# A change to a kernel

A Trainium2 kernel in Tile. Each change is traced through the code before it is run; then its result is given, and at the end why.

## The inputs

From the reference program:

~~~python
D_MODEL = 1024
BATCH = 1
SEQ = 512
DEPTH = 2
D_PLE = 256
D_LRU = 3 * D_MODEL // 4
D_RET = 3 * D_MODEL // 4
D_SGU = D_MODEL // 2
D_MIX = D_LRU + D_RET + D_SGU
LRU_BLOCKS = 8
LRU_BLOCK_DIM = D_LRU // LRU_BLOCKS
CONV_WIDTH = 4
LRU_C = 8.0
RET_HEADS = 6
RET_HEAD_DIM = D_RET // RET_HEADS
RET_CHUNK = 128
ROPE_BASE = 10000.0
SGU_GROUPS = 4
SGU_GROUP_DIM = D_SGU // SGU_GROUPS
SGU_CHUNK = 128
D_IN = 2 * D_LRU + 4 * D_RET + 3 * D_SGU
EPS = 1e-6
kernel_name = "hymba_lru_retention_sgu_trunk"
_first_inputs = setup_inputs
_narrow_inputs = setup_inputs
~~~

The reference program's inputs, by name, type and shape:

~~~text
x: float32 [1, 512, 1024]
p: float32 [2, 1, 512, 256]
positions: int32 [1, 512]
mix_norm: float32 [2, 1024]
w_in: float32 [2, 1024, 6144]
lru_conv_w: float32 [2, 4, 768]
lru_conv_b: float32 [2, 768]
lru_w_a: float32 [2, 8, 96, 96]
lru_b_a: float32 [2, 768]
lru_w_x: float32 [2, 8, 96, 96]
lru_b_x: float32 [2, 768]
lru_lambda: float32 [2, 768]
ret_norm: float32 [2, 768]
sgu_ln_g: float32 [2, 512]
sgu_ln_b: float32 [2, 512]
sgu_w_s: float32 [2, 4, 128, 128]
sgu_b_s: float32 [2, 4, 128]
w_out: float32 [2, 2048, 1024]
ple_norm: float32 [2, 1024]
w_ple_gate: float32 [2, 1024, 1024]
w_ple_proj: float32 [2, 256, 1024]
final_norm: float32 [1024]
~~~

## The kernel

This version passes the check below.

~~~python
from collections import deque
from contextlib import ExitStack
import numpy as np
import concourse.bass as bass
import concourse.tile as tile
from concourse import mybir
from concourse._compat import with_exitstack
F32 = mybir.dt.float32
F32R = mybir.dt.float32r
I32 = mybir.dt.int32
AF = mybir.ActivationFunctionType
ALU = mybir.AluOpType
P = 128
DM, S, DEPTH = 1024, 512, 2
KD = DM // P
NH, DH = 6, 128
D_LRU, D_RET, D_SGU = 768, 768, 512
RET_DECAY = 1.0 - 2.0 ** (-5.0 - np.arange(6))
CHUNK_DECAY = [float(x) for x in RET_DECAY**128]
OFF = {"xl": 0, "gl": 768, "q": 1536, "k": 2304, "v": 3072, "gr": 3840, "u": 4608, "vs": 5120, "gs": 5632}
EPS = 1e-6
LB, NB = 96, 8
LRU_GROUPS = [(0, 1), (2, 3), (4, 5), (6, 7)]
FAST = (("W11", "x11", "X"), ("W21", "x12", "Z"), ("Ta", "u1", "Y"), ("Tc", "v2", "X"), ("Tb", "v3", "X"), ("W22", "u4", "Y"), ("Td", "x22", "X"))
FIRST = ("W11", "W21", "Ta")
RSQRT_MAGIC = 1597463007.0
ROUND = 12582912.0
V_MIX, V_PLE, V_FIN, V_CW, V_CB, V_BA, V_BX, V_LAM, V_RN = 0, 16, 32, 40, 88, 100, 116, 132, 148
V_LG, V_LB, NVEC = 160, 168, 176
LOOK = 4
WARM = 11
def plan():
    out = []
    for l in range(DEPTH):
        out += [(l, "in", OFF["xl"] + P * f, 1024) for f in range(6)]
        out += [(l, "fast", (name, c), 1024) for name, _, _ in FAST for c in range(2)]
        lg = [(l, "lg", g, 2 * LB * len(LRU_GROUPS[g])) for g in range(4)]
        for c in range(4):
            if c % 2 == 1:
                out += [lg[c // 2]]
            out += [(l, "in", OFF["u"] + P * c, 1024), (l, "in", OFF["gs"] + P * c, 1024)]
        out += [(l, "osg", 0, 1024), (l, "osg", 1, 1024), lg[2], (l, "osg", 2, 1024), (l, "osg", 3, 1024), lg[3]]
        for h in range(NH):
            if h == 4:
                out += [(l, "inv", (OFF["v"] + P * h, kh), 1024) for kh in range(2)]
            out += [(l, "in", OFF[n] + P * h, 1024) for n in ("k", "q", "gr")]
        out += [(l, "in", OFF["gl"] + P * f, 1024) for f in range(6)]
        for f in range(0, 8, 2):
            out += [(l, "oret", f, 768), (l, "oret", f + 1, 768), (l, "olru", f, 768), (l, "olru", f + 1, 768)]
        out += [(l, "p", 0, 1024)]
        for f in range(8):
            out += [(l, "gate", P * f, 1024)]
            if f % 4 == 0:
                out += [(l, "pp", f // 4, 1024)]
    return out
def blocks_of(chunk):
    l, kind, idx, n = chunk
    if kind != "fast":
        return [chunk]
    return [(l, "quad", (q, idx[1]), n) for q in {"Ta": ("W12",), "Tc": ("W22",), "Tb": ("W12", "W22"), "Td": ("W21",)}.get(idx[0], idx[:1])]
def stored():
    return list(dict.fromkeys(b for chunk in plan() for b in blocks_of(chunk)))
def rows(chunk):
    return LB if chunk[1] == "lg" else P
SLOTS = [
    {"y": range(0, 16), "uy": range(16, 32), "v": range(36, 40), "vs": range(32, 36), "xc": range(16, 20), "sgu": range(22, 30), "v45": (30, 31),
     "ret": list(range(22, 30)) + list(range(32, 36)), "lru": list(range(36, 40)) + list(range(16, 22)) + [30, 31], "p": range(32, 36)},
    {"y": range(16, 32), "uy": range(0, 16), "v": range(36, 40), "vs": range(32, 36), "xc": range(0, 4), "sgu": range(6, 14), "v45": (14, 15),
     "ret": list(range(6, 14)) + list(range(32, 36)), "lru": list(range(36, 40)) + list(range(0, 6)) + [14, 15], "p": range(0, 4)},
    {"y": range(0, 0)},
]
@with_exitstack
def trunk(ctx, tc, a):
    nc = tc.nc
    cp = ctx.enter_context(tc.tile_pool(name="cp", bufs=1))
    wp = ctx.enter_context(tc.tile_pool(name="wp", bufs=4))
    tp = ctx.enter_context(tc.tile_pool(name="tp", bufs=2))
    ps = ctx.enter_context(tc.tile_pool(name="ps", bufs=4, space=bass.MemoryType.PSUM))
    V, SC, G, T = nc.vector, nc.scalar, nc.gpsimd, nc.tensor
    def f32(t):
        return t.bitcast(F32)
    def slot_tiles(slots, name):
        return [cp.tile([P, S], F32, tag=f"a{s}", name=f"{name}{i}") for i, s in enumerate(slots)]
    def act_tiles(slots, name):
        t = [cp.tile([P, S], F32R, tag=f"a{s}", name=f"{name}{i}") for i, s in enumerate(slots)]
        return list(zip(t[0::2], t[1::2]))
    chunks = plan()
    at, offs = 0, {}
    for b in stored():
        offs[b] = at
        at += rows(b) * b[3]
    st = {"raw": 0, "cv": 0, "use": 0}
    raws, ready, sums = {}, {}, {}
    def halves(i, n):
        return [slice(0, n // 2), slice(n // 2, n)] if i < 2 else [slice(0, n)]
    def source(b):
        return a["wall"][offs[b] : offs[b] + rows(b) * b[3]].rearrange("(p c) -> p c", p=rows(b))
    def after(i):
        l, kind, idx, n = chunks[i]
        before = {"Ta": "W11", "Tc": "Ta", "Td": "Tc"}.get(idx[0]) if kind == "fast" else None
        return chunks.index((l, kind, (before, idx[1]), n)) if before else -1
    def emit_raw():
        i = st["raw"]
        l, kind, idx, n = chunks[i]
        m = rows(chunks[i])
        running = kind == "fast" and idx[0] in ("W11", "Ta", "Tc", "Td")
        if after(i) >= 0:
            r = sums[idx[1]]
        elif running:
            r = sums[idx[1]] = wp.tile([P, 1024], F32, tag="rawq", name=f"rawq{i}", bufs=2)
        else:
            r = wp.tile([P, 1024], F32, tag="raw", name=f"raw{i}")
        for k, b in enumerate(blocks_of(chunks[i])):
            if k or after(i) >= 0:
                G.dma_start(out=r, in_=source(b), accum_op=ALU.add)
            else:
                for c in halves(i, n):
                    nc.sync.dma_start(out=r[:m, c], in_=source(b)[:, c])
        raws[i] = r
        st["raw"] += 1
    def emit_cv():
        i = st["cv"]
        l, kind, idx, n = chunks[i]
        r = raws.pop(i)
        if kind == "p":
            x = act_tiles(SLOTS[l]["p"], f"p{l}_")
            for k in range(2):
                SC.copy(x[k][0], r[:, S * k : S * k + S])
                V.tensor_sub(x[k][1], r[:, S * k : S * k + S], f32(x[k][0]))
            ready[i] = x
        else:
            hi = wp.tile([P, 1024], F32R, tag="whi", name=f"whi{i}")
            lo = wp.tile([P, 1024], F32R, tag="wlo", name=f"wlo{i}")
            m = rows(chunks[i])
            for c in halves(i, n):
                if i < 2:
                    V.tensor_copy(hi[:m, c], r[:m, c])
                else:
                    SC.copy(hi[:m, c], r[:m, c])
                if kind == "in" and idx < OFF["gl"] and i > 3:
                    SC.activation(lo[:m, c], r[:m, c], AF.Copy, scale=-1.0)
                    G.dma_start(out=lo[:m, c], in_=source(chunks[i])[:, c], accum_op=ALU.add)
                else:
                    V.tensor_sub(lo[:m, c], r[:m, c], f32(hi[:m, c]))
            ready[i] = (hi, lo)
        st["cv"] += 1
    def prefetch(upto):
        while st["cv"] < min(upto, len(chunks)):
            while st["raw"] < min(st["cv"] + 3, len(chunks)) and after(st["raw"]) < st["cv"]:
                emit_raw()
            emit_cv()
    def take(l, kind, idx):
        i = st["use"]
        assert chunks[i][:3] == (l, kind, idx), (chunks[i], l, kind, idx)
        prefetch(i + 1)
        st["use"] += 1
        return ready.pop(i)
    bg = deque()
    side = []
    def step(pe, evict=None, look=LOOK, n_bg=3, pre=None):
        prefetch(st["use"] + look)
        pe()
        for e in side:
            e[0] -= 1
        while side and side[0][0] <= 0:
            side.pop(0)[1]()
        for _ in range(min(n_bg, len(bg))):
            bg.popleft()()
        if pre:
            pre()
        if evict:
            evict()
    def drain():
        while bg:
            bg.popleft()()
    def mm3(out, wh, wl, xh, xl, first, last, more=False):
        T.matmul(out, wh, xh, start=first, stop=False, skip_group_check=more)
        T.matmul(out, wh, xl, start=False, stop=False, skip_group_check=more)
        T.matmul(out, wl, xh, start=False, stop=last, skip_group_check=more)
    def bank(tag="mm", bufs=4, shape=(P, S), name="acc"):
        return ps.tile(list(shape), F32, tag=tag, name=name, bufs=bufs)
    cst = cp.tile([P, 4], F32, name="cst")
    V.memset(cst[:, 0:1], float(np.float32(np.pi / 2)))
    V.memset(cst[:, 1:2], 1e-34)
    SC.activation(cst[:, 2:3], cst[:, 0:1], AF.Square)
    vec = cp.tile([P, NVEC], F32, name="vec")
    nc.scalar.dma_start(out=vec, in_=a["vecs"])
    hT = cp.tile([P, KD, S], F32, name="hT")
    for d in range(KD):
        nc.sync.dma_start(out=hT[:, d, :], in_=a["xT"][:, d, :])
        if d < 2:
            emit_raw()
    spt = tp.tile([P, S], F32, tag="r0", name="spt")
    lam, *sp_tmp = [spt[:, 2 * NB * i : 2 * NB * i + 2 * NB] for i in range(5)]
    nc.sync.dma_start(out=lam, in_=a["vecs"][:, V_LAM : V_LAM + 2 * NB])
    ident = cp.tile([P, P], F32, name="ident")
    nc.sync.dma_start(out=ident, in_=a["ident"])
    inv = cp.tile([P, 2], F32, name="inv")
    nc.sync.dma_start(out=inv, in_=a["rope_c"])
    retc = cp.tile([P, 3 * NH], F32, name="retc")
    nc.sync.dma_start(out=retc, in_=a["ret_c"])
    cosT = cp.tile([P, S], F32, name="cosT")
    sinT = cp.tile([P, S], F32, name="sinT")
    posi = cosT.bitcast(I32)
    nc.sync.dma_start(out=posi, in_=a["positions"].partition_broadcast(P))
    ones = cp.tile([P, P], F32, name="ones")
    V.memset(ones, 1.0)
    mask = cp.tile([P, P], F32, name="mask")
    G.affine_select(mask, ones, pattern=[[1, P]], compare_op=ALU.is_ge, fill=0.0, base=0, channel_multiplier=-1)
    onesr = cp.tile([P, P], F32R, name="onesr")
    V.tensor_copy(onesr, ones)
    warm = bank("o", 1, name="warm")
    for _ in range(WARM):
        T.matmul(warm[:, :P], ones, ones, start=True, stop=True)
    def ret_c(i, h):
        return retc[:, NH * i + h : NH * i + h + 1]
    def col(base, i):
        return vec[:, base + i : base + i + 1]
    def rsqrt(v, n):
        y = tp.tile([P, n], F32, tag="rs_y", name="rs_y", bufs=4)
        t = tp.tile([P, n], F32, tag="rs_t", name="rs_t", bufs=4)
        V.tensor_scalar(y.bitcast(I32), v.bitcast(I32), -0.5, RSQRT_MAGIC, op0=ALU.mult, op1=ALU.add)
        for _ in range(3):
            V.tensor_mul(t, y, y)
            V.scalar_tensor_tensor(t, t, -0.5, v, op0=ALU.mult, op1=ALU.mult)
            V.scalar_tensor_tensor(y, t, 1.5, y, op0=ALU.add, op1=ALU.mult)
        return y
    nrm = {}
    def norm_tile(d, wbase, x):
        h = hT[:, d, :]
        if x is not None:
            SC.activation(x[d][0], h, AF.Copy, scale=col(wbase, d))
            V.scalar_tensor_tensor(x[d][1], h, col(wbase, d), f32(x[d][0]), op0=ALU.mult, op1=ALU.subtract)
        norm_square(d, slice(0, S))
    def norm_square(d, c):
        n = c.stop - c.start
        sq = tp.tile([P, S], F32, tag="sq", name=f"sq{d}")
        SC.activation(sq[:, :n], hT[:, d, c], AF.Square)
        if d == 0:
            nrm["acc"] = tp.tile([P, S], F32, tag="m2", name="nacc")
            nrm["sq0"] = sq
        elif d == 1:
            V.tensor_add(nrm["acc"], nrm["sq0"], sq)
        else:
            if n < S and d == KD - 1:
                nrm["last"] = sq
            else:
                (V if d == KD - 1 else G).tensor_add(nrm["acc"][:, c], nrm["acc"][:, c], sq[:, :n])
    def norm_stat(t0=0, nt=4, diag=True):
        v = tp.tile([P, nt], F32, tag="nv", name="nv")
        if diag:
            pst = bank("st", 1, (P, 4), name="nst")
            for t in range(nt):
                T.matmul(pst[:, t : t + 1], nrm["acc"][:, P * (t0 + t) : P * (t0 + t) + P], ones[:, 0:1], start=True, stop=True)
            V.tensor_scalar(v, pst, 1.0 / DM, EPS, op0=ALU.mult, op1=ALU.add)
        else:
            pst = [bank(tag, 1, (P, 1), name="nst" + tag) for tag in ("st", "o")]
            for t in range(nt):
                T.matmul(pst[t], nrm["acc"][:, P * (t0 + t) : P * (t0 + t) + P], ones[:, 0:1], start=True, stop=False)
            for t in range(nt):
                T.matmul(pst[t], nrm["last"][:, P * t : P * t + P], ones[:, 0:1], start=False, stop=True)
            for t in range(nt):
                V.tensor_scalar(v[:, t : t + 1], pst[t], 1.0 / DM, EPS, op0=ALU.mult, op1=ALU.add)
        r = rsqrt(v, nt)
        if not diag:
            return r
        rh = tp.tile([P, 4], F32R, tag="rh", name="rh")
        rl = tp.tile([P, 4], F32R, tag="rl", name="rl")
        V.tensor_copy(rh, r)
        V.tensor_sub(rl, r, f32(rh))
        nrm["dg"] = [tp.tile([P, S], F32R, tag=t, name="n" + t, bufs=b) for t, b in (("sgm", 1), ("sq", 2))]
        for x, dg in zip((rh, rl), nrm["dg"]):
            for t in range(4):
                V.tensor_scalar(dg[:, P * t : P * t + P], ident, f32(x)[:, t : t + 1], None, op0=ALU.mult)
        nrm["r"] = r
    def norm_bcast():
        R = bank("st", 1, name="nR")
        T.matmul(R, onesr, nrm["dg"][0], start=True, stop=False)
        T.matmul(R, onesr, nrm["dg"][1], start=False, stop=True)
        nrm["R"] = tp.tile([P, S], F32, tag="R", name="R", bufs=1)
        SC.copy(nrm["R"], R)
        rn = tp.tile([P, 8], F32, tag="rn", name="rn")
        V.tensor_copy(rn[:, 0:4], nrm["r"])
        V.tensor_mul(rn[:, 4:8], nrm["r"], nrm["r"])
        nrm["rn"] = rn
    def feat_steps(l, y, kinds, evicts, look=LOOK, n_bg=3, mid=None):
        accs = []
        def pe():
            ws = [take(l, *k) for k in kinds]
            for _ in kinds:
                accs.append(bank())
            for k in range(KD):
                for acc, (wh, wl) in zip(accs, ws):
                    mm3(acc, wh[:, P * k : P * k + P], wl[:, P * k : P * k + P], *y[k], k == 0, k == KD - 1)
            if mid:
                mid()
        step(pe, lambda: [e(acc) for e, acc in zip(evicts, accs)], look=look, n_bg=n_bg)
    def tok_steps(l, y, off, evict):
        ws = []
        for th in range(2):
            accs = []
            def pe():
                if not ws:
                    ws.extend([take(l, "inv", (off, 0)), take(l, "inv", (off, 1))])
                acc = bank(shape=(P, 2, 256))
                accs.append(acc)
                for j in range(2):
                    t = slice(P * (2 * th + j), P * (2 * th + j) + P)
                    for k in range(KD):
                        wh, wl = ws[k // 4]
                        c = slice(256 * (k % 4), 256 * (k % 4) + 256)
                        mm3(acc[:, j, :], y[k][0][:, t], y[k][1][:, t], wh[:, c], wl[:, c], k == 0, k == KD - 1)
            step(pe, lambda: evict(th, accs[0]), look=LOOK if th == 0 else LOOK - 2)
    def split_to(x, src, e=None):
        SC.copy(x[0], src)
        (e or V).tensor_sub(x[1], src, f32(x[0]))
    def silu_scaled(acc, name):
        x = tp.tile([P, S], F32, tag="sg", name=f"sx{name}", bufs=3)
        V.tensor_mul(x, acc, nrm["R"])
        SC.activation(x, x, AF.Silu)
        return x
    def parts(x, bits, n):
        out = []
        for _ in range(n):
            if x == 0.0:
                break
            e = np.floor(np.log2(x))
            q = 2.0 ** (e - bits + 1)
            h = np.floor(x / q) * q
            out.append(float(h))
            x -= h
        return out
    def rope_tables():
        ang = tp.tile([P, S], F32, tag="m2", name="ang")
        n1 = tp.tile([P, S], F32, tag="r0", name="n1")
        n2 = tp.tile([P, S], F32, tag="r1", name="n2")
        big = 2 * np.pi * 2.0**14
        c1 = parts(big, 9, 5)
        c2 = parts(2 * np.pi, 9, 5)
        tmp = tp.tile([P, S], F32, tag="m2", name="angt")
        p2 = float(np.float32(2 * np.pi))
        def red(n, c, out=ang, x=ang):
            return lambda: V.scalar_tensor_tensor(out, n, -c, x, op0=ALU.mult, op1=ALU.add)
        def first():
            V.tensor_copy(ang, posi)
            V.tensor_scalar(ang, ang, inv[:, 0:1], None, op0=ALU.mult)
        def rnd(n, m, x=ang):
            def f():
                V.tensor_scalar(n, x, float(1.0 / m), ROUND, op0=ALU.mult, op1=ALU.add)
                V.tensor_scalar(n, n, -ROUND, None, op0=ALU.add)
            return f
        def last():
            V.tensor_scalar(ang, ang, float(np.float32(3.1415925)), -float(np.float32(3.1415925)), op0=ALU.min, op1=ALU.max)
            SC.activation(sinT, ang, AF.Sin, scale=inv[:, 1:2])
            SC.activation(n1, ang, AF.Abs)
            SC.activation(cosT, n1, AF.Sin, scale=-1.0, bias=cst[:, 0:1])
        ops = [first, rnd(n1, big), red(n1, c1[0]), red(n1, c1[1])]
        ops += [red(n1, c1[2], out=tmp), red(n1, c1[3], out=tmp, x=tmp), rnd(n2, 2 * np.pi, x=tmp), red(n2, c2[0])]
        ops += [red(n1, c1[2]), red(n2, c2[1]), red(n1, c1[3]), red(n2, c2[2]), red(n1, c1[4]), red(n2, c2[3]), red(n2, c2[4])]
        ops += [rnd(n1, 2 * np.pi), red(n1, p2), red(n1, 2 * np.pi - p2), last]
        return ops
    sp4 = cp.tile([P, 2 * NB], F32, name="sp4")
    spm8 = cp.tile([P, 2 * NB], F32, name="spm8")
    def softplus():
        e, d, s, q = sp_tmp
        V.tensor_scalar(d, lam, -1.0, None, op0=ALU.mult)
        V.tensor_tensor(e, lam, d, op=ALU.max)
        SC.activation(e, e, AF.Exp, scale=-1.0)
        V.tensor_scalar(s, e, 2.0, None, op0=ALU.add)
        V.reciprocal(s, s)
        V.tensor_mul(s, s, e)
        V.tensor_mul(q, s, s)
        V.tensor_scalar(e, q, 1.0 / 17, 1.0 / 15, op0=ALU.mult, op1=ALU.add)
        for k in (13, 11, 9, 7, 5, 3, 1):
            V.tensor_mul(e, e, q)
            V.tensor_scalar(e, e, 1.0 / k, None, op0=ALU.add)
        V.tensor_mul(e, e, s)
        V.tensor_scalar(d, d, 0.0, None, op0=ALU.max)
        V.scalar_tensor_tensor(d, e, 2.0, d, op0=ALU.mult, op1=ALU.add)
        V.tensor_scalar(sp4, d, 4.0, None, op0=ALU.mult)
        V.tensor_scalar(spm8, d, -8.0, None, op0=ALU.mult)
    y = act_tiles(SLOTS[0]["y"], "y0_")
    norm_tile(0, V_MIX, y)
    prefetch(1)
    for d in range(1, KD):
        norm_tile(d, V_MIX, y)
    def norm_finish():
        norm_stat()
        norm_bcast()
    for l in range(DEPTH):
        U = cp.tile([LB, NB, S], F32, tag="U", name="U")
        xc = {}
        def lru_split(g):
            def f():
                for b, x in zip(LRU_GROUPS[g], act_tiles(SLOTS[l]["xc"], f"xc{l}{g}_")):
                    SC.copy(x[0][:LB], U[:, b, :])
                    V.tensor_sub(x[1][:LB], U[:, b, :], f32(x[0])[:LB])
                    xc[b] = x
            return f
        uy = act_tiles(SLOTS[l]["uy"], f"uy{l}_")
        def fast_sums(j):
            z = [tp.tile([P, S], F32, tag="sq", name=f"fz{j}{i}") for i in range(2)]
            e = [tp.tile([P, 2, 256], F32, tag="m2", name=f"fe{j}{i}") for i in range(2)]
            def sums():
                for i in range(2):
                    SC.activation(z[i], hT[:, 2 * j + i, :], AF.Copy, scale=col(V_MIX + 8 * l, 2 * j + i))
                n1, n2 = slice(0, 256), slice(256, 512)
                V.tensor_sub(e[0][:, 0, :], z[0][:, n2], z[1][:, n2])
                V.tensor_sub(e[0][:, 1, :], e[0][:, 0, :], z[0][:, n1])
                V.tensor_sub(e[1][:, 0, :], z[0][:, n1], z[0][:, n2])
                V.tensor_add(e[1][:, 1, :], z[1][:, n1], e[0][:, 1, :])
            def split():
                for i in range(2):
                    split_to(uy[2 * j + i], e[i].rearrange("p a b -> p (a b)"))
            return [sums, split]
        def fast_operand(name, k, t):
            if name[0] == "x":
                x, c = y[2 * k + int(name[2]) - 1], 256 * (int(name[1]) - 1)
            else:
                i = ("u1", "v2", "v3", "u4").index(name)
                x, c = uy[2 * k + i // 2], 256 * (i % 2)
            c = slice(c + P * t, c + P * t + P)
            return x[0][:, c], x[1][:, c]
        def blocks(c):
            at = P * c
            while at < P * c + P:
                b, r = divmod(at, LB)
                n = min(LB - r, P * c + P - at)
                yield b, r, at - P * c, n
                at += n
        def conv(c):
            def f(acc):
                u = tp.tile([P, S], F32, tag="r1", name=f"xcv{c}")
                xs = tp.tile([P, S], F32, tag="sg", name=f"xs{c}", bufs=3)
                V.tensor_mul(xs, acc, nrm["R"])
                SC.activation(u, xs, AF.Identity, scale=col(V_CW, l * 24 + 18 + c), bias=col(V_CB, l * 6 + c))
                for j in range(1, 4):
                    V.scalar_tensor_tensor(u[:, j:], xs[:, : S - j], col(V_CW, l * 24 + 6 * (3 - j) + c), u[:, j:], op0=ALU.mult, op1=ALU.add)
                for b, r, r0, n in blocks(c):
                    nc.scalar.dma_start(out=U[r : r + n, b, :], in_=u[r0 : r0 + n, :])
            return f
        feat_steps(l, y, [("in", 0), ("in", P)], [conv(0), conv(1)], mid=norm_finish)
        bg.extend([f for j in range(4) for f in fast_sums(j)])
        for c in range(2, 6):
            feat_steps(l, y, [("in", P * c)], [conv(c)])
            if l == 0 and c == 2:
                softplus()
        rn = nrm["rn"]
        bs = cp.tile([P, 512], F32, tag="qk", name="bs")
        ws = cp.tile([P, 4, P], F32, tag="qq", name="ws")
        bt = cp.tile([P, 512], F32, tag="qt", name="bt")
        nc.sync.dma_start(out=bs, in_=a["sgu_b_s"][l].partition_broadcast(P))
        nc.sync.dma_start(out=ws, in_=a["wsT"][l])
        G.affine_select(ws, ws, pattern=[[0, 4], [1, P]], compare_op=ALU.is_ge, fill=0.0, base=0, channel_multiplier=-1)
        vs = slot_tiles(SLOTS[l]["vs"], f"vs{l}_")
        v4 = slot_tiles(SLOTS[l]["v"], f"v{l}_")
        bst = tp.tile([P, 4, 2, 6], F32, tag="bst", name="bst", bufs=1)
        mv = tp.tile([P, 4, 2], F32, tag="mv", name="mv", bufs=1)
        def ln_stats(t):
            for c in range(2):
                V.bn_stats(bst[:, t, c, :], vs[t][:, 256 * c : 256 * c + 256])
        banks = {}
        def fast_step(name, xn, at):
            first = name in FIRST
            def pe():
                ws = [take(l, "fast", (name, c)) for c in range(2)]
                if first:
                    banks[at] = [bank() for _ in range(2)]
                for t in range(2):
                    for k in range(4):
                        wh, wl = ws[k // 2]
                        c = slice(512 * (k % 2), 512 * (k % 2) + 512)
                        xh, xl = fast_operand(xn, k, t)
                        mm3(banks[at][t], xh, xl, wh[:, c], wl[:, c], first and k == 0, k == 3, more=not first)
            def ev():
                for t in range(2):
                    acc = banks[at][t]
                    if name == "W11":
                        SC.copy(v4[t], acc)
                    elif name == "W21":
                        V.tensor_add(v4[t], acc, v4[t])
                    elif name == "Tc":
                        SC.copy(vs[t], acc)
                    elif name == "Tb":
                        SC.copy(vs[2 + t], acc)
                        V.tensor_sub(vs[2 + t], banks["Y"][t], vs[2 + t])
                        ln_stats(2 + t)
                    elif name == "W22":
                        V.tensor_sub(vs[t], acc, vs[t])
                        ln_stats(t)
                    elif name == "Td":
                        SC.copy(v4[2 + t], acc)
            step(pe, ev, n_bg=3)
        def ln_apply():
            for t in range(4):
                V.bn_aggr(mv[:, t, :], bst[:, t, :, :])
            vv = tp.tile([P, 4], F32, tag="nv", name="lnv")
            V.tensor_mul(vv, mv[:, :, 1], rn[:, 4:8])
            V.tensor_scalar(vv, vv, EPS, None, op0=ALU.add)
            r = rsqrt(vv, 4)
            V.tensor_mul(r, r, rn[:, 0:4])
            for t in range(4):
                V.tensor_scalar(vs[t], vs[t], mv[:, t, 0:1], r[:, t : t + 1], op0=ALU.subtract, op1=ALU.mult)
        def bias_rows():
            rs = bank("o", 1, name="rs")
            T.matmul(rs, ones, ws.rearrange("p a b -> p (a b)"), start=True, stop=True)
            for c in range(4):
                g = slice(P * c, P * c + P)
                V.scalar_tensor_tensor(bt[:, g], rs[:, g], col(V_LB, 4 * l + c), bs[:, g], op0=ALU.mult, op1=ALU.add)
        def lru_group(g):
            rts, Ts, sTs, wsg = {}, {}, {}, []
            grp = LRU_GROUPS[g]
            def gate_step(gate, b):
                accs = []
                def pe():
                    if not wsg:
                        wsg.extend(take(l, "lg", g))
                    acc = (bank("sc", 2) if gate else bank())[:LB]
                    accs.append(acc)
                    c = LB * (gate * len(grp) + b - grp[0])
                    mm3(acc, wsg[0][:LB, c : c + LB], wsg[1][:LB, c : c + LB], xc[b][0][:LB], xc[b][1][:LB], True, True)
                def ev():
                    t = tp.tile([P, S], F32, tag=f"r{gate}", name=f"rg{gate}{b}")[:LB]
                    SC.activation(t, accs[0], AF.Sigmoid, bias=col(V_BA if gate == 0 else V_BX, l * NB + b)[:LB])
                    if gate == 0:
                        rts[b] = t
                    else:
                        V.tensor_mul(U[:, b, :], U[:, b, :], t)
                step(pe, ev, look=LOOK if (gate == 0 and b == grp[0]) else LOOK - 1, n_bg=1)
            for b in grp:
                for gate in range(2):
                    gate_step(gate, b)
            def tanh_exp():
                for b in grp:
                    Ts[b] = tp.tile([P, S], F32, tag="r1", name=f"lT{b}")[:LB]
                    SC.activation(Ts[b], rts[b], AF.Tanh, scale=sp4[:LB, l * NB + b : l * NB + b + 1])
                for b in grp:
                    SC.activation(rts[b], rts[b], AF.Exp, scale=spm8[:LB, l * NB + b : l * NB + b + 1])
            def sqrts():
                for b in grp:
                    sTs[b] = tp.tile([P, S], F32, tag="sq", name=f"sT{b}")[:LB]
                    SC.activation(sTs[b], Ts[b], AF.Sqrt, bias=cst[:LB, 1:2])
            def recur(b):
                def f():
                    u, A = U[:, b, :], rts[b]
                    V.scalar_tensor_tensor(A, A, 1.0, Ts[b], op0=ALU.add, op1=ALU.mult)
                    V.tensor_scalar(A, A, -1.0, 1.0, op0=ALU.mult, op1=ALU.add)
                    V.scalar_tensor_tensor(Ts[b], A, 1.0, sTs[b], op0=ALU.add, op1=ALU.mult)
                    V.tensor_mul(u, u, Ts[b])
                    V.tensor_tensor_scan(u, A, u, 0.0, op0=ALU.mult, op1=ALU.add)
                return f
            bg.extend([tanh_exp, sqrts] + [recur(b) for b in grp])
        drain()
        if l == 0:
            bg.extend(rope_tables())
        for product in FAST[:-1]:
            fast_step(*product)
        bg.extend([ln_apply, bias_rows])
        fast_step(*FAST[-1])
        drain()
        sm = act_tiles(SLOTS[l]["sgu"], f"sm{l}_")
        for c in range(4):
            hold = {}
            def mix():
                mx = bank("o", 1, (P, 4, P), name="mx")
                for n in range(4):
                    T.matmul(mx[:, n, :], vs[n][:, P * c : P * c + P], ws[:, c, :], start=True, stop=True)
                m1 = tp.tile([P, 4, P], F32, tag="m2", name=f"m1_{c}")
                b = bt[:, P * c : P * c + P].unsqueeze(1).to_broadcast([P, 4, P])
                V.scalar_tensor_tensor(m1, mx, col(V_LG, 4 * l + c), b, op0=ALU.mult, op1=ALU.add)
                m1 = m1.rearrange("p a b -> p (a b)")
                V.tensor_mul(m1, m1, nrm["R"])
                hold["m1"] = m1
            def u_ev(acc):
                hold["m2"] = tp.tile([P, S], F32, tag="m2", name=f"m2_{c}")
                V.tensor_mul(hold["m2"], hold["m1"], acc)
            def g_ev(acc):
                sg = silu_scaled(acc, f"s{c}")
                m2 = hold["m2"]
                def fin(c=c):
                    V.tensor_mul(m2, m2, sg)
                    split_to(sm[c], m2)
                bg.append(fin)
            if c % 2 == 1:
                drain()
                lru_group(c // 2)
            feat_steps(l, y, [("in", OFF["u"] + P * c)], [u_ev], mid=mix)
            if c % 2 == 0:
                bg.append(lru_split(c // 2))
            feat_steps(l, y, [("in", OFF["gs"] + P * c)], [g_ev])
        def sgu_out():
            for f in range(4):
                accs = []
                if f == 1:
                    bg.append(lru_split(2))
                elif f == 2:
                    drain()
                    lru_group(2)
                elif f == 3:
                    bg.append(lru_split(3))
                def pe():
                    wh, wl = take(l, "osg", f)
                    for j in range(2):
                        acc = bank()
                        accs.append(acc)
                        for k in range(4):
                            c = slice(256 * k + P * j, 256 * k + P * j + P)
                            mm3(acc, wh[:, c], wl[:, c], *sm[k], k == 0, k == 3)
                def ev():
                    for j in range(2):
                        d = 2 * f + j
                        V.tensor_add(hT[:, d, :], hT[:, d, :], accs[j])
                step(pe, ev)
        drain()
        sgu_out()
        drain()
        lru_group(3)
        rm = act_tiles(SLOTS[l]["ret"], f"rm{l}_")
        def values(h, n):
            if h < 4:
                return v4[n][:, P * h : P * h + P]
            return v45[n // 2].rearrange("p (a b) -> p a b", a=2)[:, n % 2, P * (h % 2) : P * (h % 2) + P]
        for h in range(NH):
            if h == 4:
                v45 = slot_tiles(SLOTS[l]["v45"], f"v45{l}_")
                tok_steps(l, y, OFF["v"] + P * h, lambda th, acc: SC.copy(v45[th].rearrange("p (a b) -> p a b", a=2), acc))
            hd = {}
            def rope_ev(nm):
                def f(acc):
                    t = cp.tile([P, S], F32, tag="qt", name=f"rt{nm}{h}")
                    o = cp.tile([P, S], F32, tag="q" + nm, name=f"{nm}{h}")
                    V.tensor_mul(t[0:64, :], acc[64:128, :], sinT[64:128, :])
                    V.tensor_mul(t[64:128, :], acc[0:64, :], sinT[0:64, :])
                    V.tensor_mul(o, acc, cosT)
                    V.tensor_add(o, o, t)
                    hd[nm] = o
                return f
            def g_ev(acc):
                hd["sg"] = silu_scaled(acc, f"r{h}")
            feat_steps(l, y, [("in", OFF["k"] + P * h)], [rope_ev("k")])
            feat_steps(l, y, [("in", OFF["q"] + P * h)], [rope_ev("q")])
            def scores(h=h, hd=hd):
                k, q = hd["k"], hd["q"]
                kf = tp.tile([P, 8], F32, tag="kf", name=f"kf{h}")
                V.tensor_scalar(kf[:, 0:4], rn[:, 4:8], ret_c(0, h), None, op0=ALU.mult)
                V.tensor_scalar(kf[:, 4:8], rn[:, 4:8], ret_c(1, h), None, op0=ALU.mult)
                b = bank("sc", 2, (P, 4, P), name="sc")
                t = bank("sc", 2, (P, 4, P), name="kt")
                s = tp.tile([P, 4, P], F32, tag="r1", name=f"s{h}")
                kn = tp.tile([P, 4, P], F32, tag="r0", name=f"kn{h}")
                for n in range(3):
                    T.transpose(t[:, n, :], k[:, P * n : P * n + P], ident)
                for n in range(4):
                    c = slice(P * n, P * n + P)
                    T.matmul(b[:, n, :], k[:, c], q[:, c], start=True, stop=True)
                for n in range(3):
                    SC.activation(kn[:, n, :], t[:, n, :], AF.Copy, scale=kf[:, 4 + n : 5 + n])
                for n in range(4):
                    V.scalar_tensor_tensor(s[:, n, :], b[:, n, :], kf[:, n : n + 1], mask, op0=ALU.mult, op1=ALU.mult)
                hd["s"], hd["kn"] = s, kn
            def states(h=h, hd=hd):
                kv = bank("st", 1, (P, 4, P), name="kv")
                st_ = tp.tile([P, 4, P], F32, tag="r1", name=f"st{h}")
                for n in range(3):
                    T.matmul(kv[:, n, :], hd["kn"][:, n, :], values(h, n), start=True, stop=True)
                for n in range(3):
                    if n == 0:
                        V.tensor_copy(st_[:, 0, :], kv[:, 0, :])
                    else:
                        V.scalar_tensor_tensor(st_[:, n, :], st_[:, n - 1, :], CHUNK_DECAY[h], kv[:, n, :], op0=ALU.mult, op1=ALU.add)
                hd["st"] = st_
            def omm(h=h, hd=hd):
                o = bank("o", 1, name="o")
                for n in range(4):
                    c = slice(P * n, P * n + P)
                    T.matmul(o[:, c], hd["s"][:, n, :], values(h, n), start=True, stop=n == 0)
                    if n:
                        T.matmul(o[:, c], hd["q"][:, c], hd["st"][:, n - 1, :], start=False, stop=True)
                of = tp.tile([P, 8], F32, tag="of", name=f"of{h}")
                V.tensor_scalar(of[:, 0:4], rn[:, 0:4], ret_c(2, h), None, op0=ALU.mult)
                V.tensor_mul(of[:, 4:8], of[:, 0:4], of[:, 0:4])
                oq = cp.tile([P, 4, P], F32, tag="qt", name="oq")
                SC.activation(oq.rearrange("p a b -> p (a b)"), o, AF.Square)
                v = tp.tile([P, 4], F32, tag="nv", name="ov")
                V.reduce_sum(v, oq, axis=mybir.AxisListType.X)
                V.scalar_tensor_tensor(v, v, 1.0 / DH, of[:, 4:8], op0=ALU.mult, op1=ALU.mult)
                V.tensor_scalar(v, v, EPS, None, op0=ALU.add)
                r = rsqrt(v, 4)
                V.tensor_mul(r, r, of[:, 0:4])
                ob = tp.tile([P, S], F32, tag="sq", name="ob")
                for t in range(4):
                    SC.activation(ob[:, P * t : P * t + P], o[:, P * t : P * t + P], AF.Copy, scale=r[:, t : t + 1])
                hd["ob"] = ob
            def otr(h=h, hd=hd):
                oT = bank("o", 1, name="oT")
                for t in range(4):
                    c = slice(P * t, P * t + P)
                    T.transpose(oT[:, c], hd["ob"][:, c], ident)
                m = tp.tile([P, S], F32, tag="m2", name=f"rm{h}")
                V.scalar_tensor_tensor(m, oT, col(V_RN, l * 6 + h), hd["sg"], op0=ALU.mult, op1=ALU.mult)
                split_to(rm[h], m)
            feat_steps(l, y, [("in", OFF["gr"] + P * h)], [g_ev])
            side.extend([[1, scores], [2, states], [3, omm], [5, otr]])
            side.sort(key=lambda e: e[0])
        ml = act_tiles(SLOTS[l]["lru"], f"ml{l}_")
        for c in range(6):
            hc = tp.tile([P, S], F32, tag="r0", name=f"hc{c}")
            for b, r, r0, n in blocks(c):
                nc.scalar.dma_start(out=hc[r0 : r0 + n, :], in_=U[r : r + n, b, :])
            def gl_ev(acc):
                sg = silu_scaled(acc, f"l{c}")
                V.tensor_mul(hc, hc, sg)
                split_to(ml[c], hc)
            feat_steps(l, y, [("in", OFF["gl"] + P * c)], [gl_ev])
        z = act_tiles(SLOTS[l]["y"], f"z{l}_")
        for f in range(0, 8, 2):
            accs = {}
            for kind, x, first in (("oret", rm, True), ("olru", ml, False)):
                for j in range(2):
                    def pe():
                        wh, wl = take(l, kind, f + j)
                        if first:
                            accs[j] = bank()
                        for k in range(6):
                            c = slice(P * k, P * k + P)
                            mm3(accs[j], wh[:, c], wl[:, c], *x[k], first and k == 0, not first and k == 5)
                    def ev():
                        if not first:
                            d = f + j
                            V.tensor_add(hT[:, d, :], hT[:, d, :], accs[j])
                            norm_tile(d, V_PLE + 8 * l, z)
                    step(pe, ev)
        last = l == DEPTH - 1
        y = None if last else act_tiles(SLOTS[l + 1]["y"], f"y{l + 1}_")
        x = take(l, "p", 0)
        wpp = None
        tails = [(f, slice(0, S)) for f in range(KD)]
        if last:
            tails = tails[:6] + [(f, slice(256 * c, 256 * c + 256)) for c in range(2) for f in (6, 7)]
        wg, fins = {}, []
        for f, tk in tails:
            n = tk.stop - tk.start
            accs = []
            def pe(f=f, tk=tk, n=n, accs=accs):
                nonlocal wpp
                if f not in wg:
                    wg[f] = take(l, "gate", P * f)
                if f % 4 == 0:
                    wpp = take(l, "pp", f // 4)
                acc, b = bank(), bank("sc", 2, name=f"pp{f}")
                accs.extend([acc[:, :n], b[:, :n]])
                wh, wl = wg[f]
                for k in range(KD):
                    c = slice(P * k, P * k + P)
                    mm3(acc[:, :n], wh[:, c], wl[:, c], z[k][0][:, tk], z[k][1][:, tk], k == 0, k == KD - 1)
                for k in range(2):
                    c = slice(S * k + P * (f % 4), S * k + P * (f % 4) + P)
                    mm3(b[:, :n], wpp[0][:, c], wpp[1][:, c], x[k][0][:, tk], x[k][1][:, tk], k == 0, k == 1)
                if f == 1:
                    norm_finish()
            def ev(f=f, tk=tk, n=n, accs=accs):
                g = tp.tile([P, S], F32, tag="sg", name=f"pg_{f}", bufs=3)[:, :n]
                h = hT[:, f, tk]
                V.tensor_mul(g, accs[0], nrm["R"][:, tk])
                SC.activation(g, g, AF.Sigmoid)
                V.tensor_mul(g, g, accs[1])
                V.tensor_add(h, h, g)
                if last:
                    norm_square(f, tk)
                    SC.activation(h, h, AF.Copy, scale=col(V_FIN, f))
                else:
                    norm_tile(f, V_MIX + 8 * (l + 1), y)
            if f == 0:
                first_ev = ev
            step(pe, None if f == 0 else ev, pre=first_ev if f == 1 else None)
            if last and f == KD - 1:
                fins.append((tk.start // P, norm_stat(tk.start // P, 2, False)))
    for t0, r in fins:
        for t in range(2):
            tok = slice(P * (t0 + t), P * (t0 + t) + P)
            for half in range(2):
                acc = bank()
                for d in range(4):
                    T.transpose(acc[:, P * d : P * d + P], hT[:, 4 * half + d, tok], ident)
                o = cp.tile([P, S], F32, tag=f"a{32 + 2 * (t0 + t) + half}", name=f"o{t0}{t}{half}")
                if half == 0 or t0 == 0:
                    SC.activation(o, acc, AF.Copy, scale=r[:, t : t + 1])
                else:
                    V.tensor_scalar(o, acc, r[:, t : t + 1], None, op0=ALU.mult)
                nc.sync.dma_start(out=a["out"][tok, S * half : S * half + S], in_=o)
def layout(inp):
    f = np.float32
    w_in, w_out = inp["w_in"], inp["w_out"]
    p = np.ascontiguousarray(inp["p"][:, 0].transpose(0, 2, 1)).reshape(DEPTH, 2, P, S)
    def kt(w, r0, n, f0, nf):
        return w[r0 : r0 + n * P, f0 : f0 + nf].reshape(n, P, nf).transpose(1, 0, 2)
    arrs = []
    for l, kind, idx, n in stored():
        if kind == "quad":
            k, f0 = int(idx[0][1]) - 1, OFF[("v", "vs")[int(idx[0][2]) - 1]]
            x = np.stack([w_in[l][P * j : P * j + P, f0 : f0 + 512] for j in (4 * idx[1] + k, 4 * idx[1] + 2 + k)], 1)
        elif kind == "p":
            x = p[l].transpose(1, 0, 2)
        elif kind == "pp":
            x = kt(inp["w_ple_proj"][l], 0, 2, 512 * idx, 512)
        elif kind == "in":
            x = kt(w_in[l], 0, 8, idx, P)
        elif kind == "inv":
            x = kt(w_in[l], 512 * idx[1], 4, idx[0], 256)
        elif kind == "lg":
            b = LRU_GROUPS[idx]
            x = np.concatenate([inp[w][l, b[0] : b[-1] + 1].transpose(1, 0, 2).reshape(LB, -1) for w in ("lru_w_a", "lru_w_x")], 1)
        elif kind == "osg":
            x = kt(w_out[l], 1536, 4, 256 * idx, 256)
        elif kind == "oret":
            x = kt(w_out[l], 768, 6, P * idx, P)
        elif kind == "olru":
            x = kt(w_out[l], 0, 6, P * idx, P)
        else:
            x = kt(inp["w_ple_gate"][l], 0, 8, idx, P)
        assert x.size == rows((l, kind)) * n
        arrs.append(x.reshape(-1))
    def cols(v):
        return v.reshape(-1, P).T
    def cols96(v):
        return np.concatenate([v.reshape(-1, LB).T, np.zeros((P - LB, v.size // LB), f)])
    vecs = np.concatenate([(cols96 if k in ("lru_b_a", "lru_b_x", "lru_lambda") else cols)(inp[k]) for k in ("mix_norm", "ple_norm", "final_norm", "lru_conv_w", "lru_conv_b", "lru_b_a", "lru_b_x", "lru_lambda", "ret_norm", "sgu_ln_g", "sgu_ln_b")], 1)
    assert vecs.shape == (P, NVEC)
    half = DH // 2
    invf = (10000.0 ** (-np.arange(half) / half)).astype(f)
    sgn = np.concatenate([np.ones(half, f), -np.ones(half, f)])
    g, at = RET_DECAY[None, :], np.arange(P)[:, None]
    ret_c = np.concatenate([g ** -(at + 1.0) * DH**-0.5, g ** (P - 1.0 - at) * DH**-0.5, g ** (at + 1.0)], 1)
    return {
        "wall": np.concatenate(arrs),
        "xT": np.ascontiguousarray(inp["x"][0].T.reshape(KD, P, S).transpose(1, 0, 2)),
        "vecs": np.ascontiguousarray(vecs),
        "positions": np.ascontiguousarray(inp["positions"][0]),
        "rope_c": np.stack([np.concatenate([invf, invf]), sgn], 1),
        "ident": np.eye(P, dtype=f),
        "ret_c": ret_c.astype(f),
        "sgu_b_s": np.ascontiguousarray(inp["sgu_b_s"].reshape(DEPTH, 512)),
        "wsT": np.ascontiguousarray(inp["sgu_w_s"].transpose(0, 3, 1, 2)),
    }
def kernel(**inputs):
    import concourse.bacc as _bacc
    from concourse.bass_utils import run_bass_kernel_spmd as _run
    nc = _bacc.Bacc("TRN2", target_bir_lowering=False, num_devices=1)
    arrays = layout({k: np.asarray(v) for k, v in inputs.items()})
    aps = {n: nc.dram_tensor(f"in_{n}", x.shape, mybir.dt.from_np(x.dtype), kind="ExternalInput").ap() for n, x in arrays.items()}
    aps["out"] = nc.dram_tensor("out_dram", (S, DM), F32, kind="ExternalOutput").ap()
    with tile.TileContext(nc) as tc:
        trunk(tc, aps)
    r = _run(nc, [{f"in_{n}": x for n, x in arrays.items()}], core_ids=[0])
    return r.results[0]["out_dram"].reshape(1, S, DM)
~~~

## The check

Each version is built for the chip and then run in the instruction-level simulator with its race detector on. The run must end, and the outputs must be finite and agree with the reference within bounds. A version can fail by a data race, a semaphore race, a deadlock, NaN or inf, wrong values, a read of memory that it has not written, or a refusal by the build. The simulator fills memory that was never written with NaN and refuses most reads of bytes that still belong to an earlier tile. Tile gives a tile its slot at its first write; tiles of one tag take their slots in the order in which the code first writes them, while other ready work may be reordered; a deadlock over slots is found when the kernel is built.

## Change 1, to the kernel above

~~~diff
--- before.py
+++ after.py
@@ -21,7 +21,7 @@
 EPS = 1e-6
 LB, NB = 96, 8
 LRU_GROUPS = [(0, 1), (2, 3), (4, 5), (6, 7)]
-FAST = (("W11", "x11", "X"), ("W21", "x12", "Z"), ("Ta", "u1", "Y"), ("Tc", "v2", "X"), ("Tb", "v3", "X"), ("W22", "u4", "Y"), ("Td", "x22", "X"))
+FAST = (("W11", "x11", "X"), ("W21", "x12", "Z"), ("Ta", "u1", "Y"), ("Tc", "v2", "X"), ("Tb", "v3", "X"), ("Td", "x22", "X"), ("W22", "u4", "Y"))
 FIRST = ("W11", "W21", "Ta")
 RSQRT_MAGIC = 1597463007.0
 ROUND = 12582912.0
@@ -156,8 +156,9 @@
         st["use"] += 1
         return ready.pop(i)
     bg = deque()
+    lazy = deque()
     side = []
-    def step(pe, evict=None, look=LOOK, n_bg=3, pre=None):
+    def step(pe, evict=None, look=LOOK, n_bg=3, pre=None, n_lazy=1):
         prefetch(st["use"] + look)
         pe()
         for e in side:
@@ -166,6 +167,8 @@
             side.pop(0)[1]()
         for _ in range(min(n_bg, len(bg))):
             bg.popleft()()
+        for _ in range(min(n_lazy, len(lazy))):
+            lazy.popleft()()
         if pre:
             pre()
         if evict:
@@ -283,7 +286,7 @@
         V.tensor_copy(rn[:, 0:4], nrm["r"])
         V.tensor_mul(rn[:, 4:8], nrm["r"], nrm["r"])
         nrm["rn"] = rn
-    def feat_steps(l, y, kinds, evicts, look=LOOK, n_bg=3, mid=None):
+    def feat_steps(l, y, kinds, evicts, look=LOOK, n_bg=3, mid=None, n_lazy=1):
         accs = []
         def pe():
             ws = [take(l, *k) for k in kinds]
@@ -294,7 +297,7 @@
                     mm3(acc, wh[:, P * k : P * k + P], wl[:, P * k : P * k + P], *y[k], k == 0, k == KD - 1)
             if mid:
                 mid()
-        step(pe, lambda: [e(acc) for e, acc in zip(evicts, accs)], look=look, n_bg=n_bg)
+        step(pe, lambda: [e(acc) for e, acc in zip(evicts, accs)], look=look, n_bg=n_bg, n_lazy=n_lazy)
     def tok_steps(l, y, off, evict):
         ws = []
         for th in range(2):
@@ -331,13 +334,10 @@
             x -= h
         return out
     def rope_tables():
-        ang = tp.tile([P, S], F32, tag="m2", name="ang")
-        n1 = tp.tile([P, S], F32, tag="r0", name="n1")
-        n2 = tp.tile([P, S], F32, tag="r1", name="n2")
+        ang, n1, n2, tmp = slot_tiles((20, 21, 30, 31), "rope")
         big = 2 * np.pi * 2.0**14
         c1 = parts(big, 9, 5)
         c2 = parts(2 * np.pi, 9, 5)
-        tmp = tp.tile([P, S], F32, tag="m2", name="angt")
         p2 = float(np.float32(2 * np.pi))
         def red(n, c, out=ang, x=ang):
             return lambda: V.scalar_tensor_tensor(out, n, -c, x, op0=ALU.mult, op1=ALU.add)
@@ -428,21 +428,24 @@
                 n = min(LB - r, P * c + P - at)
                 yield b, r, at - P * c, n
                 at += n
+        xs_at = slot_tiles([*SLOTS[l]["vs"], *SLOTS[l]["v"][2:]], f"xs{l}_")
         def conv(c):
-            def f(acc):
+            xs = xs_at[c]
+            def taps():
                 u = tp.tile([P, S], F32, tag="r1", name=f"xcv{c}")
-                xs = tp.tile([P, S], F32, tag="sg", name=f"xs{c}", bufs=3)
-                V.tensor_mul(xs, acc, nrm["R"])
                 SC.activation(u, xs, AF.Identity, scale=col(V_CW, l * 24 + 18 + c), bias=col(V_CB, l * 6 + c))
                 for j in range(1, 4):
                     V.scalar_tensor_tensor(u[:, j:], xs[:, : S - j], col(V_CW, l * 24 + 6 * (3 - j) + c), u[:, j:], op0=ALU.mult, op1=ALU.add)
                 for b, r, r0, n in blocks(c):
                     nc.scalar.dma_start(out=U[r : r + n, b, :], in_=u[r0 : r0 + n, :])
+            def f(acc):
+                V.tensor_mul(xs, acc, nrm["R"])
+                lazy.append(taps)
             return f
         feat_steps(l, y, [("in", 0), ("in", P)], [conv(0), conv(1)], mid=norm_finish)
         bg.extend([f for j in range(4) for f in fast_sums(j)])
         for c in range(2, 6):
-            feat_steps(l, y, [("in", P * c)], [conv(c)])
+            feat_steps(l, y, [("in", P * c)], [conv(c)], n_lazy=0)
             if l == 0 and c == 2:
                 softplus()
         rn = nrm["rn"]
@@ -465,7 +468,7 @@
             def pe():
                 ws = [take(l, "fast", (name, c)) for c in range(2)]
                 if first:
-                    banks[at] = [bank() for _ in range(2)]
+                    banks[at] = [bank("sc", 2) if at == "Z" else bank() for _ in range(2)]
                 for t in range(2):
                     for k in range(4):
                         wh, wl = ws[k // 2]
@@ -490,7 +493,7 @@
                         ln_stats(t)
                     elif name == "Td":
                         SC.copy(v4[2 + t], acc)
-            step(pe, ev, n_bg=3)
+            step(pe, ev)
         def ln_apply():
             for t in range(4):
                 V.bn_aggr(mv[:, t, :], bst[:, t, :, :])
@@ -551,13 +554,12 @@
                 return f
             bg.extend([tanh_exp, sqrts] + [recur(b) for b in grp])
         drain()
+        bg.append(bias_rows)
+        for product in FAST:
+            fast_step(*product)
+        ln_apply()
         if l == 0:
-            bg.extend(rope_tables())
-        for product in FAST[:-1]:
-            fast_step(*product)
-        bg.extend([ln_apply, bias_rows])
-        fast_step(*FAST[-1])
-        drain()
+            lazy.extend(rope_tables())
         sm = act_tiles(SLOTS[l]["sgu"], f"sm{l}_")
         for c in range(4):
             hold = {}
@@ -615,6 +617,8 @@
         sgu_out()
         drain()
         lru_group(3)
+        while lazy:
+            lazy.popleft()()
         rm = act_tiles(SLOTS[l]["ret"], f"rm{l}_")
         def values(h, n):
             if h < 4:
~~~

### Trace

1. The hunks in order.
 - `FAST`: Td now comes before W22. Touches `plan()`, `after`, tags `rawq`/`raw`/`whi`/`wlo`, and banks X and Y.
 - `lazy` deque, and `step`/`feat_steps` with `n_lazy`: trace-time order only.
 - `rope_tables`: four tiles move from tags m2/r0/r1 to cp slots a20, a21, a30, a31.
 - `conv`: `xs` moves from tag sg to `xs_at`, in slots 32-35 and 38, 39; the taps are deferred into `lazy`.
 - conv loop: `n_lazy=0`.
 - `fast_step`: Z banks come from tag sc.
 - Driver: `bias_rows` is queued before the products, `ln_apply()` is called directly, rope goes to `lazy`, a `drain()` is gone.
 - A loop empties `lazy` before `rm`.

2. Product order. Does Td before W22 change any sum? X receives W11, Tc, Tb, Td; Y receives Ta, W22. Neither sequence changed within itself. Tb's evict reads `banks["Y"][t]` and needs Ta alone; Tb is still before W22. W22's evict, `V.tensor_sub(vs[t], acc, vs[t])`, needs `vs[t]` from Tc, which is earlier. Td's evict reads X after Tb. Both tables compute the same values.

3. Weight stream. Let Tc half 0 be chunk i. The new order is Tc i, i+1; Tb i+2, i+3; Td i+4, i+5; W22 i+6, i+7. Td adds into Tc's `rawq` tile, so Tc's conversion must be traced first: `after(st["raw"]) < st["cv"]`. Td half 0 is eligible once `raw = i+4 < cv+3`, so cv ≥ i+2, and `after` = i is below that. Half 1 gives cv ≥ i+3 against i+1. Tc against Ta, two chunks apart, is untouched: it pauses one trip and is emitted after Ta's conversion, before its own `raws.pop`. `stored()` is used by both `offs` and `layout`, so DRAM offsets agree. `take` asserts the order, and `fast_step` walks the same `FAST`. Closed.

4. PSUM. Tags are mm 4, sc 2, o 1, st 1: 8 banks, unchanged. X takes two mm banks at W11, Z two sc banks at W21, Y two mm banks at Ta. X and Y fill mm until Td's and W22's evicts; no other mm bank is asked for inside the FAST loop. Each conv acc was released by its multiply `V.tensor_mul(xs, acc, nrm["R"])`. In sc, the earlier users in layer 1 are layer 0's `pp` tiles, whose evicts precede; the next are the gate steps of `lru_group(0)`, after W21's evict. Could one group's start clear another's bits? The Trainium skill's PSUM page says a first matmul clears the whole bank on its quadrants, but X, Y and Z each hold whole banks. Continuations pass `first and k == 0` as False, so they accumulate onto written bits.

5. New operands. `V.tensor_add(v4[t], acc, v4[t])` has one PSUM input, as before. `xs` is written from one PSUM bank and the SBUF `R`. The taps read SBUF only. Everything is legal for Vector and Scalar, and GpSimd touches no PSUM.

6. When do the taps run? `step` goes pe, side, bg, lazy, pre, evict. The first feat step has an empty `lazy`, then its evicts write xs0 and xs1 and append taps 0 and 1. The steps c = 2..5 use `n_lazy=0` and append taps 2..5. The seven fast steps pop one each: W11 tap 0, W21 tap 1, Ta tap 2, Tc tap 3, Tb tap 4, Td tap 5, W22 none. Each xs is fully written by a [P, S] multiply before its tap. `norm_finish` runs inside pe through `mid`, so `R` exists before the first multiply.

7. Do `vs`/`v4` overwrite an xs too early? Slots are a32 = xs0/vs0, a33 = xs1/vs1, a34 = xs2/vs2, a35 = xs3/vs3, a38 = xs4/v4[2], a39 = xs5/v4[3]. W11 and W21 write only v4[0], v4[1], in a36, a37. Tc writes vs0, vs1 in its evict; taps 0 and 1 are two and more steps earlier. Tb writes vs2, vs3; taps 2 and 3 are done. Td writes v4[2], v4[3] in its evict; tap 4 ran at Tb and tap 5 runs in Td's own step, before evict. Each slot's next holder follows the previous holder's last read in code, so no slot cycle arises and no tile is read after loss.

8. Layer 1 entry. a32-a35 last held `p0_`, read through layer 0's last gate step; a38, a39 held `ml`, read at the `olru` steps. xs in layer 1 is first written after the next feat step. Layer 1's own p chunk goes to slots 0-3. `taps` binds `l` late, but all six run inside their own layer, so `col(V_CW, l * 24 ...)` is right. Closed.

9. U. The taps' DMAs now fill U during the FAST loop. `lru_split(0)` is appended after the u feat step of c = 0 and runs in the gs step, later. U's layer-0 readers (`hc` DMAs) precede layer 1's taps. Tile orders the DMA-to-engine dependencies. All of 768 = 8 x 96 rows are covered by taps 0..5.

10. Rope. `lazy` is empty at the W22 step's end, then takes 19 ops. Pops come one per step: 8 u/gs feat steps, 8 gate steps, 4 osg steps, 4 gate steps of group 2, 4 of group 3, making 28. The last op thus runs in time, and `while lazy` covers the rest before the first `rope_ev`. Are a20, a21, a30, a31 free? In layer 0 they held `uy` pairs (2 and 7), last read by the fast products, W22's u4 included. The xc tiles take 16-19 and sm 22-29. The next holders are `v45` at h == 4 and `ml` after the heads. `first` writes ang from `posi`, n1 is written by `rnd`, tmp by `red(..., out=tmp)`, n2 by its `rnd`: all before reads. `posi` aliases `cosT`, which only `last` overwrites.

11. Does the missing `drain()` lose work? The drain before FAST empties `fast_sums`, so uy is written before the u1 product. `bias_rows` is popped in the W11 step; bs, ws and bt are defined above it, ws after its DMA and mask. It uses bank o, held earlier only by `warm` or layer 0's finished `oT`. Its `bt` is complete before `mix`. Nothing else remains in bg.

12. `ln_apply()` runs after W22's evict: `bst` for t = 2, 3 was written at Tb, for 0, 1 at W22. So `bn_aggr` reads written bytes for all four, and `mix` reads `vs` afterwards. In the old order it also followed W22.

13. Space and tags: xs and rope reuse existing 2 KiB cp slots; sg, r0, r1, m2 keep their widths. In r1, the taps' `u` tiles are freed by their U DMAs. `spt` in r0 ends at `softplus`, still traced at c = 2 before any later r0 writer.

14. Weighing. The riskiest new access is v4[3] over xs5 in a39, written in the very step that runs tap 5. It closes on `lazy.popleft()()` standing before `evict()` in `step`. The next riskiest, rope over `uy`, closes because rope is queued only after the seventh product. No fault was found on any line, so a pass is forecast, with some room left for scheduling of slots.

Verdict before the run: it passes the check (chance of passing: 93 in 100).

### Result

The version passed the check. It also gave the right result on a Trainium2 chip.

## Why change 1 passed

A near version deadlocked:

~~~text
DeadlockException: Deadlock detected!
Tile kf2_2132 (needed by I-2133, InstTensorScalarPtr from kernel.py::653) is waiting for a slot of tag 'kf' of pool 'tp' (bufs=2); all of that tag's slots are held by kf0_1779, kf1_1951.
Tile of2_2252 (needed by I-2253, InstTensorScalarPtr from kernel.py::688) is waiting for a slot of tag 'of' of pool 'tp' (bufs=2); all of that tag's slots are held by of0_1890, of1_2071.
Tile m2_0_955 (needed by I-956, InstTensorTensor from kernel.py::582) is waiting for a slot of tag 'm2' of pool 'tp' (bufs=2); all of that tag's slots are held by ang_896, m1_0_950.
[cut]
~~~

From that version to this one:

~~~diff
--- before.py
+++ after.py
@@ -335,11 +335,8 @@
         return out
     def rope_tables():
-        ang = tp.tile([P, S], F32, tag="m2", name="ang")
-        n1 = tp.tile([P, S], F32, tag="r0", name="n1")
-        n2 = tp.tile([P, S], F32, tag="r1", name="n2")
+        ang, n1, n2, tmp = slot_tiles((20, 21, 30, 31), "rope")
         big = 2 * np.pi * 2.0**14
         c1 = parts(big, 9, 5)
         c2 = parts(2 * np.pi, 9, 5)
-        tmp = tp.tile([P, S], F32, tag="m2", name="angt")
         p2 = float(np.float32(2 * np.pi))
         def red(n, c, out=ang, x=ang):
@@ -558,9 +555,8 @@
             bg.extend([tanh_exp, sqrts] + [recur(b) for b in grp])
         drain()
-        for product in FAST[:-1]:
+        bg.append(bias_rows)
+        for product in FAST:
             fast_step(*product)
-        bg.extend([ln_apply, bias_rows])
-        fast_step(*FAST[-1])
-        drain()
+        ln_apply()
         if l == 0:
             lazy.extend(rope_tables())
~~~

The place most likely to break is rope's scratch. `lazy.extend(rope_tables())` spreads its 19 operations over one step each, so `ang` and `n1` stay live through the SGU mixing steps. The line that keeps this right is `ang, n1, n2, tmp = slot_tiles((20, 21, 30, 31), "rope")`. In layer 0 those slots' `uy` tiles are dead after the products, and the next holders (`v45`, `ml`) come after rope's last operation.

The near version kept `ang` and `angt` on tag `m2`, which has two buffers. Its message names the pair: `m2_0_955` waits while `ang_896` and `m1_0_950` hold both. `m1_0` is last read by `V.tensor_mul(hold["m2"], hold["m1"], acc)`, which needs the slot for `m2_0`. `ang` is released only after rope finishes, and rope must first write `angt`, which comes later in code order on the same tag. The deciding rules are that `m2` has two slots (code and message) and that tiles of one tag are first written in code order (the check's text).

The `kf` and `of` waits are likely consequences. Before the change, rope ran from `bg`: 18 operations in six steps, the last in the seventh, and `drain()` followed before any `m1`. The near deadlock yields no program for a chip.

The trace in hindsight. Step 10 decided it: the free life of a20, a21, a30, a31 and 19 operations against 28 steps, both correct on recount. It did not say why rope had to leave `m2`, and step 14 ranked v4[3] over xs5 above it.

Two side remarks are false, neither affecting the verdict. Step 11, "The drain before FAST empties `fast_sums`": the eight entries are popped three, three and two in the steps at c = 2, 3 and 4, so that drain finds `bg` empty. Step 11, "held earlier only by `warm` or layer 0's finished `oT`": layer 0's `rs`, `mx` and `o` also used tag `o`.

The build settles the doubt about slot cycles, and the chip run gave the right result.

To carry over. When work is moved from a drained queue to one spread over later steps, list every tile it keeps live and check that its tag's `bufs` also covers the tiles those later steps first write before it ends.
